# A change to a kernel

A Trainium2 kernel in Tile. Each change is traced through the code before it is run; then its result is given, and at the end why.

## The inputs

From the reference program:

~~~python
D_MODEL = 1024
BATCH = 1
SEQ = 256
DEPTH = 2
DEC_BATCH = 8
DEC_SEQ = 4
PAST_LEN = 2048
PAGE_SIZE = 128
N_EVEN = (DEPTH + 1) // 2
N_ODD = DEPTH // 2
N_SUB = 3
EPS = 1e-6
A_HEADS = 8
A_KV_HEADS = 2
A_HEAD_DIM = 64
A_GROUP = A_HEADS // A_KV_HEADS
WINDOW = 128
ROPE_THETA = 500000.0
ROT_DIM = A_HEAD_DIM // 4
B_WIDTH = D_MODEL // 2
B_BLOCKS = 8
B_BLOCK_DIM = B_WIDTH // B_BLOCKS
CONV_W = 4
RG_C = 8.0
C_HEADS = 8
C_KEY_DIM = D_MODEL // C_HEADS
C_VAL_DIM = D_MODEL // C_HEADS
C_CHUNK = 32
D_FF = ((8 * D_MODEL // 3 + 127) // 128) * 128
A_Q = A_HEADS * A_HEAD_DIM
A_KV = A_KV_HEADS * A_HEAD_DIM
EVEN_IN = A_Q + 2 * A_KV + 2 * B_WIDTH
EVEN_MIX = A_Q + B_WIDTH
C_HK = C_HEADS * C_KEY_DIM
ODD_MIX = C_HEADS * C_VAL_DIM
ODD_IN = 2 * C_HK + 2 * ODD_MIX
kernel_name = 'hybrid_swa_rglru_hgrn2_macaron_step'
~~~

The reference program's inputs, by name, type and shape:

~~~text
x_prompt: float32 [1, 256, 1024]
x_sample: float32 [8, 4, 1024]
c_prompt: float32 [1, 1024]
c_sample: float32 [8, 1024]
cache_k_win: float32 [1, 8, 128, 2, 64]
cache_v_win: float32 [1, 8, 128, 2, 64]
state_conv_rglru: float32 [1, 8, 3, 512]
state_h_rglru: float32 [1, 8, 512]
state_s_hgrn: float32 [1, 8, 8, 128, 128]
norm_pre: float32 [2, 3, 1024]
norm_post: float32 [2, 3, 1024]
ada_w: float32 [2, 3, 1024, 3072]
ada_b: float32 [2, 3, 3072]
ffn1_w_in: float32 [2, 1024, 5632]
ffn1_w_out: float32 [2, 2816, 1024]
ffn2_w_in: float32 [2, 1024, 5632]
ffn2_w_out: float32 [2, 2816, 1024]
even_w_in: float32 [1, 1024, 1792]
even_w_out: float32 [1, 1024, 1024]
attn_sinks: float32 [1, 8]
rg_conv_w: float32 [1, 4, 512]
rg_conv_b: float32 [1, 512]
rg_wa: float32 [1, 8, 64, 64]
rg_ba: float32 [1, 512]
rg_wx: float32 [1, 8, 64, 64]
rg_bx: float32 [1, 512]
rg_lambda: float32 [1, 512]
odd_w_in: float32 [1, 1024, 4096]
odd_w_out: float32 [1, 1024, 1024]
hgrn_lb_logits: float32 [2, 1024]
hgrn_gnorm: float32 [1, 128]
~~~

## The kernel

This version passes the check below. Parts that the changes do not touch are left out, as marked.

~~~python
from contextlib import ExitStack
import numpy as np
import concourse.bass as bass
import concourse.tile as tile
from concourse import mybir
from concourse._compat import with_exitstack
F32 = mybir.dt.float32
F32R = mybir.dt.float32r
I32 = mybir.dt.int32
AF = mybir.ActivationFunctionType
OP = mybir.AluOpType
AX = mybir.AxisListType
D = 1024
NT = 288
NPR = 256
NSQ = 8
TS = 4
NB = 8
FB = 22
SW = 7
PW = 316
CW = 312
X0 = 259
EPS = 1e-6
NEG = -1e30
NSUB = 6
RAW, HL, AW = 2, 5, 3
OUTER, KO = 4, 8
EV = 7.0
CV = (0.5, 1.5)
WARM = (22, 1, 4)
GAP = 0.2
KEEP = 1.5
MARG = 0.1
GAPS = (0.4, 0.3, 2.0, 0.2, 0.3)
SPARE, REST = 5, 3
NCH, NC0 = 12, 8
SPAN = (231, 95, 86, 278, 102, 285)
N_SMALL = 144 + 48 + 48 + 16 + 16 + 8 + 2 + 16 + 1 + 9 + 18
NG = NT // 4
@with_exitstack
def tile_trunk(ctx: ExitStack, tc: tile.TileContext, I: dict, O: dict):
    nc = tc.nc
    SY = nc.sync
    clk = {"t": 0.0, "dma": 0.0, "step": 0.0}
# ... lines 46 to 49 left out
    def ready(*aps):
        t = 0.0
        for ap in aps:
            t = max(t, (ap if isinstance(ap, float) else avail.get(ap.tensor.name, 0.0)) + 0.12)
        return t
    def place(e, r, c):
        q = held[e]
        while q and q[0][1] < clk["t"]:
            q.pop(0)
        i = 0
        while i < len(q) and q[i][0] < r + c:
            r = max(r, q[i][1])
            i += 1
        q.insert(i, (r, r + c))
        return r + c
    def cost(e, name, n, ins, out, kw):
        if e == "V":
            return 0.07 + n / 960
        if e == "G":
            return 0.15 + n / 475
        src = bass.MemoryType.PSUM in str(ins[0].space) if ins else False
        return (0.05 if src else 0.092) + n / 1200
    class Timed:
        def __init__(self, e, key):
            self.e, self.key = e, key
        def __getattr__(self, name):
            f = getattr(self.e, name)
            if "dma" in name:
                return f
            def call(*args, **kw):
                r = f(*args, **kw)
                self.note(name, args, kw)
                return r
            return call
        def note(self, name, args, kw):
# ... lines 85 to 88 left out
            if k == "P":
                n = out.free_size()
                start = max([clk["t"]] + [avail.get(v.tensor.name, 0.0) + 0.12 for v in ins])
                if name == "transpose":
                    c = 0.11
                elif "float32r" in str(ins[0].dtype):
                    c = n / 2400 + 0.003
                elif kw["lhsT"].free_size() <= 32:
                    c = max(n / 2400, 0.02) + 0.04
                elif n <= 64 and kw["lhsT"].free_size() == 64:
                    c = 0.085
                else:
# ... lines 101 to 108 left out
            for o in (out, kw.get("accum_out")):
                if o is not None and o.tensor.name not in parts:
                    avail[o.tensor.name] = max(end, avail.get(o.tensor.name, 0.0)) if o.tensor.name in shared else end
            clk["step"] = max(clk["step"], end)
    V, A, G, T = Timed(nc.vector, "V"), Timed(nc.scalar, "A"), Timed(nc.gpsimd, "G"), Timed(nc.tensor, "P")
    cp = ctx.enter_context(tc.tile_pool(name="cp", bufs=1))
    mp = ctx.enter_context(tc.tile_pool(name="mp", bufs=3))
    wp = ctx.enter_context(tc.tile_pool(name="wp", bufs=3))
    bp = ctx.enter_context(tc.tile_pool(name="bp", bufs=27))
    tp = ctx.enter_context(tc.tile_pool(name="tp", bufs=8))
    sp = ctx.enter_context(tc.tile_pool(name="sp", bufs=4))
    ps = ctx.enter_context(tc.tile_pool(name="ps", bufs=4, space=bass.MemoryType.PSUM))
    def flat(name, dt=F32):
        return bp.tile([128, 2 * PW], dt, tag="b", name=name)
    def dbl(name, dt=F32, w=NT):
        return flat(name, dt).rearrange("p (c t) -> p c t", c=2)[:, :, :w]
    def tmp(name, w=NT):
        return tp.tile([128, PW], F32, tag="t", name=name)[:, :w]
    def small(name, shape, tag=None, bufs=None):
        return sp.tile(shape, F32, tag=tag or "s%d" % int(np.prod(shape[1:])), name=name, bufs=bufs)
    def aux_ps(name):
        return ps.tile([128, 512], F32, tag="ps", name=name, bufs=8)
    cT = cp.tile([128, NB, 32], F32, name="cT")
    sm = cp.tile([128, N_SMALL], F32, name="sm")
    x = cp.tile([128, NB, NT], F32, name="x")
    for b in range(0, NB, 4):
        SY.dma_start(x[:, b:b + 4, :], I["xT"][:, b * NT:(b + 4) * NT].rearrange("p (b t) -> p b t", b=4))
        if b == 0:
            SY.dma_start(cT, I["cT"].rearrange("p (k m) -> p k m", k=NB))
    SY.dma_start(sm, I["small"])
    at = 0
    def take(n):
        nonlocal at
        at += n
        return sm[:, at - n:at]
    adab = take(144)
    gpre = take(48)
    gpost = take(48)
    cw = take(16)
    cb, ba, bx, lam = take(4), take(4), take(4), take(4)
    sinkp = take(8)
# ... lines 150 to 154 left out
    ident = cp.tile([128, 128], F32, name="ident")
    G.dma_start(ident, I["ident"])
    pick = cp.tile([128, 4, 128], F32, name="pick")
    mean1 = cp.tile([128, 32], F32, name="mean1")
    mean2 = cp.tile([128, 32], F32, name="mean2")
    rot = cp.tile([128, 128], F32, name="rot")
    smask2 = cp.tile([32, 2, 16], I32, name="smask2")
    ones = cp.tile([128, 128], F32, name="ones")
    V.memset(ones, 1.0)
    V.memset(mean1, 1.0 / D)
    V.memset(mean2, 2.0 / D)
    G.memset(pick, 0.0)
    for j in range(4):
        G.memset(pick[32 * j:32 * j + 1, j, :], 1.0)
    def warm(n):
        p = aux_ps("warm")[:, :128] if n else None
        for _ in range(n):
            T.matmul(p, lhsT=ones, rhs=ones, start=True, stop=True)
    warm(WARM[0])
    eps = cp.tile([128, 1], F32, name="eps")
    V.memset(eps, EPS)
    gph = cp.tile([128, 48], F32, name="gph")
    for i in range(NSUB):
        V.tensor_scalar(out=gph[:, 8 * i:8 * i + 8], in0=gpost[:, 8 * i:8 * i + 8],
                        scalar1=1.0 if i % 3 == 1 else 0.5, scalar2=None, op0=OP.mult)
    last_table = [None]
    NOSYNC = mybir.DependencyInfo(mybir.DependencyClass.NoSync, mybir.DependencyReason.DATA)
    def act(out, in_, f, **kw):
        r = A.activation(out, in_, f, **kw)
        if last_table[0] is not None:
            tc.add_manual_dep(r.ins, last_table[0], NOSYNC, reason="activation table order")
        last_table[0] = r.ins.name
        return r
    def after(r, prior):
        tc.add_manual_dep(r.ins, prior.ins.name, NOSYNC, reason="order")
        return r
    class Chain:
        def __init__(self, e):
            self.e, self.key, self.last = e, e.key, None
        def __getattr__(self, name):
            def call(*args, **kw):
                r = getattr(self.e, name)(*args, **kw)
                return self.add(r)
            return call
        def add(self, r):
            if self.last is not None:
                after(r, self.last)
            self.last = r
            return r
    sc = cT
    act(sc, cT, AF.Silu)
    sides = []
    def dma_eta(nbytes, free=0.0):
        clk["dma"] = max(clk["dma"], clk["t"] + 1.2, free + 1.2) + nbytes / 0.36e6
        return clk["dma"] + 1.0
    def side(gen, *aps):
        sides.append([max(clk["t"], ready(*aps)), gen])
    def run_sides():
        moved = True
        while moved:
            moved = False
            for e in list(sides):
                if e[0] <= clk["t"]:
                    clk["step"] = clk["t"]
                    r = next(e[1], False)
                    if r is False:
                        sides.remove(e)
                    elif r is None:
                        e[0] = clk["step"] + 0.12
                    elif isinstance(r, float):
                        e[0] = clk["t"] + r
                    else:
                        e[0] = ready(*r) + MARG
                    moved = True
                    break
    def until(*aps, gap=GAP, step=None):
        while ready(*aps) > clk["t"] + gap and (step or ada_ready()):
            if ada_ready():
                (step or ada_next)()
                run_sides()
            elif ready(*aps) > clk["t"] + KEEP:
                warm(1)
            else:
                break
    def drive(main):
        for _ in main:
            run_sides()
            split_some(1)
            ada_pace()
    def drain():
        while sides:
            run_sides()
            if sides:
                fill(min(e[0] for e in sides))
    def fill(t):
        while clk["t"] + GAP < t and ada_ready():
            ada_next()
        clk["t"] = max(clk["t"], t)
# ... lines 253 to 264 left out
    def load_to(u):
        while len(raws) <= min(u, len(units) - 1):
            raw = wp.tile([128, 2048], F32, tag="raw", name="raw", bufs=RAW)
            for o in ((0, 1024) if not raws else (0,)):
                m = 1024 if not raws else 2048
                SY.dma_start(raw[:, o:o + m], units[len(raws)][:, o:o + m])
            n = 2 * (len(raws) - RAW) + 1
            avail[raw.tensor.name] = dma_eta(1 << 20, ready(*splits[n]) if 0 <= n < len(splits) else 0.0)
            raws.append(raw)
    def split_hi(q, a):
        load_to(q // 2)
        hi = wp.tile([128, 1024], F32R, tag="hi", name="whi", bufs=HL)
        lo = wp.tile([128, 1024], F32R, tag="lo", name="wlo", bufs=HL)
        splits.append((hi, lo))
        return a.activation(hi, raws[q // 2][:, 1024 * (q % 2):1024 * (q % 2) + 1024], AF.Copy)
    def split_lo(q, v):
        hi, lo = splits[q]
        return v.tensor_tensor(out=lo, in0=raws[q // 2][:, 1024 * (q % 2):1024 * (q % 2) + 1024], in1=hi.bitcast(F32),
                               op=OP.subtract)
    def split_to(q):
        while len(splits) <= min(q, nhalf - 1):
            n = len(splits)
            a, v = split_hi(n, A), split_lo(n, V)
            if "prior" in clk:
                after(a, clk["prior"][0])
                after(v, clk["prior"][1])
    def get_w(load=True):
        q = oldest[0] = wat[0]
        wat[0] += 1
        split_to(q)
        if load:
            load_to(q // 2 + RAW)
        return splits[q]
    def split_some(steps):
        rest[0] -= steps
        if rest[0] <= 0 and len(splits) < min(oldest[0] + HL, nhalf):
            split_to(len(splits))
            rest[0] = REST
    def mm3(out, w, o, hk, first, last):
        wh, wl = w[0][:, o:o + 128], w[1][:, o:o + 128]
        T.matmul(out, lhsT=wh, rhs=hk[:, 0, :], start=first, stop=False)
        T.matmul(out, lhsT=wh, rhs=hk[:, 1, :], start=False, stop=False)
        T.matmul(out, lhsT=wl, rhs=hk[:, 0, :], start=False, stop=last)
    def proj_in(n, hk, done, first=None):
        outer = OUTER
        if first:
            wat[0], oldest[0] = outer, 0
        else:
            ws = [get_w(False) for _ in range(outer)]
            oldest[0] = wat[0] - outer
        rest[0] = SPARE
        pp = [aux_ps(f"pj{j}")[:, :NT] for j in range(outer)]
        def high(k):
            o = 128 * k
            until(h_times[k, 0], gap=GAP if k else GAPS[4], step=ada_half)
            clk["t"] = max(clk["t"], ready(h_times[k, 0]))
            for j in range(outer):
                T.matmul(pp[j], lhsT=ws[j][0][:, o:o + 128], rhs=hk[k][:, 0, :], start=k == 0, stop=False)
                T.matmul(pp[j], lhsT=ws[j][1][:, o:o + 128], rhs=hk[k][:, 0, :], start=False, stop=False)
        def low(k):
            until(h_times[k, 1], gap=GAP, step=ada_half)
            clk["t"] = max(clk["t"], ready(h_times[k, 1]))
            for j in range(outer):
                T.matmul(pp[j], lhsT=ws[j][0][:, 128 * k:128 * k + 128], rhs=hk[k][:, 1, :], start=False, stop=k == NB - 1)
        for k in range(NB):
            if first:
                first(k, pp)
            else:
                high(k)
                if k:
                    low(k - 1)
            yield
        if not first:
            low(NB - 1)
        for j in range(outer):
            done(j, pp[j])
        for j in range(outer, n):
            w = get_w()
            p = aux_ps(f"pj{j}")[:, :NT]
            until(*w)
            for k in range(NB):
                mm3(p, w, 128 * k, hk[k], k == 0, k == NB - 1)
                yield
            done(j, p)
    def proj_out(nk, hk, done, late):
        for b in range(NB):
            p = aux_ps(f"y{b}")[:, :NT]
            for k in range(nk):
                o = (b * nk + k) % 8
                if o == 0:
                    w = get_w()
                    until(*w)
                if b == 0:
                    until(hk[k])
                mm3(p, w, 128 * o, hk[k], k == 0, k == nk - 1)
                if b == NB - 1 and k == nk - 3:
                    late()
                yield
            done(b, p)
    def split_x(src, hk):
        A.activation(hk[:, 0, :], src, AF.Copy)
        V.tensor_tensor(out=hk[:, 1, :], in0=src, in1=hk[:, 0, :].bitcast(F32), op=OP.subtract)
    mods = {}
    chunks = [(i, c) for i in range(NSUB) for c in range(NCH)]
    aw = []
    ada_st = {"n": 0, "acc": None, "rate": None, "next": 0.0, "limit": 0, "half": None}
    def ada_load_to(n):
        while len(aw) <= min(n, len(chunks) - 1):
            i, c = chunks[len(aw)]
            w = wp.tile([128, 2048], F32, tag="aw", name=f"aw{i}_{c}", bufs=AW)
            SY.dma_start(w, I["w_ada"][i, c])
            avail[w.tensor.name] = t = dma_eta(1 << 20)
            aw.append((w, t))
    def mod_of(i):
        if i not in mods:
            mods[i] = (mp.tile([128, 24, 9], F32, tag="mod", name=f"mod{i}", bufs=3),
                       mp.tile([128, 8, 9], F32, tag="modA", name=f"modA{i}", bufs=3),
                       mp.tile([128, 8, 9], F32, tag="modG", name=f"modG{i}", bufs=3))
        return mods[i]
    def ada_ready():
        if ada_st["half"]:
            return True
        n = ada_st["n"]
        if n >= len(chunks) or n >= ada_st["limit"]:
            return False
        ada_load_to(n)
        return aw[n][1] <= clk["t"]
    def ada_finish(i, g, acc):
        mod, mA, mG = mod_of(i)
        if clk["t"] < clk.get("hold", 0.0):
            yield clk["hold"] - clk["t"] + 0.01
        asb = flat("asb")[:, :512]
        A.activation(asb, acc, AF.Copy)
        yield [asb]
        pt = aux_ps("adaT")
        o, nj = (16, 2) if g else (0, 4)
        for b in range(4):
            if g:
                T.matmul(pt[:, 18 * b:18 * b + 18], lhsT=asb[:, 128 * b:128 * b + 128], rhs=foldg, start=True, stop=True)
            else:
                T.transpose(pt[:, 128 * b:128 * (b + 1)], asb[:, 128 * b:128 * (b + 1)], ident)
        m = 9 if g else 32
        V.tensor_tensor(
            out=mod[:, o:o + 4 * nj, :].rearrange("p (j b) m -> p b j m", b=4),
            in0=pt[:, :4 * nj * m].rearrange("p (b j m) -> p b j m", b=4, j=nj)[:, :, :, 0:9],
            in1=adab[:, 24 * i + o:24 * i + o + 4 * nj].rearrange("p (j b) -> p b j", b=4).unsqueeze(3)
            .to_broadcast([128, 4, nj, 9]),
            op=OP.add)
        V.scalar_tensor_tensor(out=mG if g else mA, in0=mod[:, 8 + 8 * g:16 + 8 * g, :], scalar=1.0,
                               in1=(gph if g else gpre)[:, 8 * i:8 * i + 8].unsqueeze(2).to_broadcast([128, 8, 9]),
                               op0=OP.add, op1=OP.mult)
    def ada_next():
        if ada_st["half"]:
            ada_rest()
        else:
            for _ in ada_steps(1):
                pass
    def ada_half():
        if ada_st["half"]:
            ada_rest()
        else:
            ada_st["half"] = ada_steps(2)
            next(ada_st["half"])
    def ada_rest():
        for _ in ada_st["half"]:
            pass
        ada_st["half"] = None
    def ada_steps(parts):
# ... lines 433 to 437 left out
        if c in (0, NC0):
            ada_st["acc"] = aux_ps(f"ada{i}{g}")
        acc = ada_st["acc"]
        w = aw[n][0]
        m = 512 // parts
        for q in range(parts):
            if q:
                yield
            for j in range(4):
                k = 2 * (c - NC0) + j // 2 if g else c
                T.matmul(acc[32 * j:32 * j + 32, m * q:m * q + m], lhsT=sc[:, k, :],
                         rhs=w[:, 512 * j + m * q:512 * j + m * q + m],
                         start=c in (0, NC0) and q == 0, stop=c in (NC0 - 1, NCH - 1) and q == parts - 1)
        ada_load_to(n + AW)
        if c in (NC0 - 1, NCH - 1):
            side(ada_finish(i, g, acc))
    def ada_plan(goal, span):
        goal = min(goal, len(chunks))
        left = goal - ada_st["n"]
        ada_st["rate"] = span / left if left > 0 else None
        ada_st["goal"] = goal
        ada_st["limit"] = goal + NCH
        ada_st["next"] = clk["t"] + (ada_st["rate"] or 0)
    def ada_pace():
        if ada_st["rate"] and clk["t"] >= ada_st["next"] and ada_st["n"] < ada_st["goal"] and ada_ready():
            ada_next()
            ada_st["next"] += ada_st["rate"]
    def ada_need(n):
        while ada_st["n"] < n or ada_st["half"]:
            ada_next()
            run_sides()
        drain()
    def table(f):
        return act(small("tab", [128, 1]), eps, f)
    def seqs(a):
        return a[:, NPR:NT].rearrange("p (s t) -> p s t", t=TS)
    def seqb(m):
        return m[:, 1:9].unsqueeze(2).to_broadcast([128, NSQ, TS])
    def rsqrt(ms, n, name):
        u, w = tmp(name), tmp(name + "w")
        V.tensor_scalar(out=w, in0=ms, scalar1=1.0 / n, scalar2=EPS, op0=OP.mult, op1=OP.add)
        act(u, ms, AF.Abs_reciprocal_sqrt, bias=eps, scale=1.0 / n)
        V.tensor_tensor(out=w, in0=w, in1=u, op=OP.mult)
        V.scalar_tensor_tensor(out=w, in0=w, scalar=-0.5, in1=u, op0=OP.mult, op1=OP.mult)
        V.scalar_tensor_tensor(out=u, in0=w, scalar=1.5, in1=u, op0=OP.add, op1=OP.mult)
        return u
    def narrow(name):
        return small(name, [128, NG], tag="nr", bufs=8)
    def sums(out, t, first, last, m=None):
        for j in range(4):
            T.matmul(out[32 * j:32 * j + 32, :], lhsT=mean1 if m is None else m, rhs=t[:, NG * j:NG * j + NG],
                     start=first, stop=last)
    def refine(u, w, v, add=None):
        t = narrow("nt")
        if add is None:
            v.tensor_tensor(out=t, in0=w, in1=u, op=OP.mult)
        else:
            v.scalar_tensor_tensor(out=t, in0=w, scalar=add, in1=u, op0=OP.add, op1=OP.mult)
        v.scalar_tensor_tensor(out=t, in0=t, scalar=-0.5, in1=u, op0=OP.mult, op1=OP.mult)
        v.scalar_tensor_tensor(out=u, in0=t, scalar=1.5, in1=u, op0=OP.add, op1=OP.mult)
    def root(w, a, name, **kw):
        u = narrow(name)
        r = act(u, w, AF.Abs_reciprocal_sqrt, **kw)
        if a:
            a.add(r)
        return u
    def spread(u, name, gap):
        until(u, gap=gap, step=ada_half)
        p = aux_ps(name)[:, :NT]
        for j in range(4):
            T.matmul(p[:, NG * j:NG * j + NG], lhsT=pick[:, j, :], rhs=u, start=True, stop=True)
        return p
    def x_stats(prior):
        w = small("xw", [128, NG], tag="xw", bufs=2)
        clk["xw"] = w
        yield 12.0
        t0 = flat("xsq")[:, :2 * NT]
        for b in range(0, NB, 2):
            t = flat("xsq")[:, :2 * NT] if b else t0
            after(A.activation(t, x[:, b:b + 2, :].rearrange("p c t -> p (c t)"), AF.Square), prior)
            if b:
                G.tensor_tensor(out=t0, in0=t0, in1=t, op=OP.add)
        yield
        p = aux_ps("xms")[:, :NG]
        for c in range(2):
            sums(p, t0[:, NT * c:NT * c + NT], c == 0, c == 1)
        V.tensor_scalar(out=w, in0=p, scalar1=EPS, scalar2=None, op0=OP.add)
    def h_tiles():
        hp = [mp.tile([128, 2, 2, NT], F32R, tag=f"h{u}", name=f"h{u}", bufs=1) for u in range(NB // 2)]
        for t in hp:
            parts[t.tensor.name] = {}
        return hp, [hp[b // 2][:, b % 2] for b in range(NB)]
    h_times = {}
    def h_mark(b, lo):
        h_times[b, lo] = clk["end"]
    def pre(i, iv, ivx, ys, v, a, g):
        mod, mA, _ = mods[i]
        hp, hk = h_tiles()
        vt = {}
        def view(b, n, t):
            return t[:, b:b + n, :] if n > 1 else t[:, b, :]
        def wide(p, n):
            return p.unsqueeze(1).to_broadcast([128, n, NT]) if n > 1 else p
        def update(b, n):
            y, xb = ys(b, n), view(b, n, x)
            v.tensor_tensor(out=y, in0=y, in1=wide(iv, n), op=OP.mult)
            v.tensor_tensor(out=xb, in0=xb, in1=y, op=OP.add)
        def scale(b, n):
            t = dbl(f"hv{b}") if n > 1 else tmp(f"hv{b}").unsqueeze(1)
            for q in range(n):
                vt[b + q] = (t, q)
            v.tensor_tensor(out=t if n > 1 else t[:, 0, :], in0=view(b, n, x), in1=wide(ivx, n), op=OP.mult)
            ts = t[:, :, NPR:].rearrange("p b (s t) -> p b s t", t=TS)
            for m, op in ((mA, OP.mult), (mod, OP.add)):
                g.tensor_tensor(out=ts, in0=ts, in1=m[:, b:b + n, 1:9].unsqueeze(3).to_broadcast([128, n, NSQ, TS]), op=op)
            for q in range(n):
                c = b + q
                p = t[:, q, :NPR]
                a.activation(hk[c][:, 0, :NPR], p, AF.Identity, scale=mA[:, c, 0:1], bias=mod[:, c, 0:1])
                if q == 0:
                    a.activation(hp[b // 2][:, b % 2:b % 2 + n, 0, NPR:], t[:, :, NPR:], AF.Copy)
                h_mark(c, 0)
                a.activation(p, p, AF.Identity, scale=mA[:, c, 0:1], bias=mod[:, c, 0:1])
        def low(b, n):
            h = hp[b // 2][:, b % 2:b % 2 + n]
            v.tensor_tensor(out=h[:, :, 1, :], in0=vt[b][0], in1=h[:, :, 0, :].bitcast(F32), op=OP.subtract)
            for q in range(n):
                h_mark(b + q, 1)
        update(0, 1)
        scale(0, 1)
        update(1, 1)
        scale(1, 1)
        low(0, 1)
        update(2, 2)
        scale(2, 2)
        low(1, 1)
        update(4, 2)
        scale(4, 2)
        low(2, 2)
        update(6, 2)
        scale(6, 2)
        low(4, 2)
        low(6, 2)
        return hk
    def pre_first():
        mod, mA, _ = mod_of(0)
        hp, hk = h_tiles()
        adab1 = cp.tile([128, 8], F32, name="adab1")
        V.tensor_scalar(out=adab1, in0=adab[:, 8:16], scalar1=1.0, scalar2=None, op0=OP.add)
        dv, da, dg = Chain(V), Chain(A), Chain(G)
        blocks, asb, vt = {}, {}, {}
        def ada_block(c):
            blocks[c] = wp.tile([128, 2048], F32, tag="aw", name=f"awf{c}", bufs=AW)
            SY.dma_start(blocks[c], I["w_ada"][0, c])
            avail[blocks[c].tensor.name] = dma_eta(1 << 20)
        def ada(c):
            acc = aux_ps(f"adaf{c}")[:, :256]
            for k in range(NB):
                j = k % 4
                T.matmul(acc[32 * j:32 * j + 32, :], lhsT=sc[:, k, :], rhs=blocks[c][:, 256 * k:256 * k + 256],
                         start=k < 4, stop=k >= 4)
            if c + AW < NB:
                ada_block(c + AW)
            if c == 0:
                load_to(1)
            if c + AW == NB - 1:
                load_to(2)
            asb[c] = tmp("asf", 256)
            da.activation(asb[c], acc, AF.Copy)
        def turn(c):
            pt = aux_ps("adaT")
            for q in range(2):
                T.matmul(pt[:, 9 * q:9 * q + 9], lhsT=asb[c][:, 128 * q:128 * q + 128], rhs=fold, start=True, stop=True)
            dv.tensor_scalar(out=mA[:, c, :], in0=pt[:, 9:18], scalar1=adab1[:, c:c + 1], scalar2=gpre[:, c:c + 1],
                             op0=OP.add, op1=OP.mult)
            dv.tensor_scalar(out=mod[:, c, :], in0=pt[:, 0:9], scalar1=adab[:, c:c + 1], scalar2=None, op0=OP.add)
        def scale(c):
            vt[c] = tmp(f"hv{c}")
            dv.tensor_tensor(out=vt[c], in0=x[:, c, :], in1=clk["ivx"], op=OP.mult)
        def shape(c):
            ts, p = seqs(vt[c]), vt[c][:, :NPR]
            for m, op in ((mA, OP.mult), (mod, OP.add)):
                dg.tensor_tensor(out=ts, in0=ts, in1=seqb(m[:, c, :]), op=op)
            da.activation(hk[c][:, 0, :NPR], p, AF.Identity, scale=mA[:, c, 0:1], bias=mod[:, c, 0:1])
            da.activation(hk[c][:, 0, NPR:], vt[c][:, NPR:], AF.Copy)
            h_mark(c, 0)
            da.activation(p, p, AF.Identity, scale=mA[:, c, 0:1], bias=mod[:, c, 0:1])
        def low(c):
            dv.tensor_tensor(out=hk[c][:, 1, :], in0=vt[c], in1=hk[c][:, 0, :].bitcast(F32), op=OP.subtract)
            h_mark(c, 1)
        def begin():
            w = small("xw", [128, NG], tag="xw", bufs=2)
            clk["xw"] = w
            da.add(table(AF.Abs_reciprocal_sqrt))
            p = aux_ps("xms")[:, :NG]
            for b in range(0, NB, 2):
                t = flat("xsq")[:, :2 * NT]
                xb = x[:, b:b + 2, :].rearrange("p c t -> p (c t)")
                if b % 4 == 0:
                    da.activation(t, xb, AF.Square)
                else:
                    dv.tensor_tensor(out=t, in0=xb, in1=xb, op=OP.mult)
                for c in range(2):
                    sums(p, t[:, NT * c:NT * c + NT], b + c == 0, b + c == NB - 1)
            dv.tensor_scalar(out=w, in0=p, scalar1=EPS, scalar2=None, op0=OP.add)
            u = root(w, da, "xiv")
            refine(u, w, dv)
            ada(0)
            warm(WARM[1])
            turn(0)
            clk["ivx"] = spread(u, "xivb", 99.0)
            split_hi(0, da)
            warm(WARM[2])
            scale(0)
            shape(0)
            split_lo(0, dv)
            scale(1)
        def step(k, pp):
            if k == 0:
                begin()
            elif k + 1 < NB:
                ada(k + 1)
            o = 512 * (k % 2)
            wh, wl = splits[k // 2]
            clk["t"] = max(clk["t"], ready(h_times[k, 0]))
            def mms(w, q):
                for j in range(4):
                    T.matmul(pp[j], lhsT=w[:, o + 128 * j:o + 128 * j + 128], rhs=hk[k][:, q, :],
                             start=k == 0 and q == 0 and w is wh, stop=k == NB - 1 and q == 1)
            mms(wh, 0)
            if 0 < k < NB - 1:
                turn(k + 1)
            mms(wl, 0)
            if k == 0:
                ada(1)
            low(k)
            if k % 2 == 0 and k < 6:
                split_hi(k // 2 + 1, da)
                split_lo(k // 2 + 1, dv)
            if k + 2 < NB:
                scale(k + 2)
            clk["t"] = max(clk["t"], ready(h_times[k, 1]))
            mms(wh, 1)
            if k == 0:
                turn(1)
            if k + 1 < NB:
                shape(k + 1)
            if k == NB - 1:
                da.add(table(AF.Silu))
                clk["prior"] = (da.last, dv.last)
                ada_st["n"] = NC0
                ada_plan(NCH + NC0, SPAN[0])
                tick = small("tick", [128, 1], tag="tick", bufs=1)
                clk["pool"] = G.tensor_copy(tick, mA[:, NB - 1, 0:1])
        ada_block(0)
        load_to(0)
        for c in range(1, AW):
            ada_block(c)
        aw.extend([None] * NC0)
        return hk, step
    def out_proj(i, nk, hk):
        mG = mods[i][2]
        final = i == NSUB - 1
        quads = []
        ss = tp.tile([128, 3, NT], F32, tag="yss", name="yss", bufs=1)
        st = {}
        ns = 1 if final else 3
        dv, da, dg = Chain(V), Chain(A), Chain(G)
        def ys(b, n=1):
            q = quads[b // 4][:, b % 4 // 2]
            return q[:, b % 2, :] if n == 1 else q
        def done(b, p):
            v, a = (dv, da) if b == NB - 1 else (V, A)
            ts = [ss[:, q, :] if b == 0 else tmp(f"ysq{q}") for q in range(ns)]
            a.activation(ts[0], p, AF.Square)
            if b % 4 == 0:
                quads.append(mp.tile([128, 2, 2, NT], F32, tag=f"h{2 + b // 4}", name=f"yg{b}", bufs=1))
            y = ys(b)
            pp, g = p[:, :NPR], mG[:, b, 0:1]
            def prompt():
                a.activation(y[:, :NPR], pp, AF.Copy, scale=g)
            def sample():
                v.tensor_tensor(out=seqs(y), in0=seqs(p), in1=seqb(mG[:, b, :]), op=OP.mult)
            if b < NB - 1 or final:
                prompt()
                sample()
                if not final:
                    v.tensor_tensor(out=ts[1], in0=x[:, b, :], in1=y, op=OP.mult)
                    a.activation(ts[2], y, AF.Square)
            else:
                def rest():
                    ysm = y[:, NPR:]
                    v.tensor_tensor(out=ts[1][:, NPR:], in0=x[:, b, NPR:], in1=ysm, op=OP.mult)
                    a.activation(ts[2][:, :NPR], pp, AF.Square, scale=g)
                    a.activation(ts[2][:, NPR:], ysm, AF.Square)
                    prompt()
                st["rest"] = rest
                v.scalar_tensor_tensor(out=ts[1][:, :NPR], in0=pp, scalar=g, in1=x[:, b, :NPR], op0=OP.mult, op1=OP.mult)
                sample()
            if 0 < b < NB - 2:
                for q in range(ns):
                    e = V if q == 1 else G
                    e.tensor_tensor(out=ss[:, q, :], in0=ss[:, q, :], in1=ts[q], op=OP.add)
            st[b] = ts
        def late():
            if not final:
                ada_need(NCH * (i + 1) + NC0)
            st["y"] = aux_ps("yms")[:, :NG]
            acc = [ss[:, q, :] for q in range(ns)]
            sums(st["y"], acc[0], True, False)
            sums(st["y"], st[NB - 2][0], False, False)
            if not final:
                st["x"] = aux_ps("xyms")
                for t in (acc, st[NB - 2]):
                    for q in (1, 2):
                        sums(st["x"][:, NG * (q - 1):NG * q], t[q], t is acc and q == 1, False, mean2 if q == 1 else None)
        drive(proj_out(nk, hk, done, late))
        until(st[NB - 1][0], gap=GAPS[0], step=ada_half)
        sums(st["y"], st[NB - 1][0], False, True)
        u = root(st["y"], da, "yiv", bias=eps)
        if not final:
            st["rest"]()
        refine(u, st["y"], dv, EPS)
        if not final:
            until(st[NB - 1][1], gap=GAPS[1], step=ada_half)
            sums(st["x"][:, 0:NG], st[NB - 1][1], False, False, mean2)
            until(st[NB - 1][2], gap=GAPS[1], step=ada_half)
            sums(st["x"][:, NG:2 * NG], st[NB - 1][2], False, True)
        if final:
            iv = spread(u, "yivb", GAPS[2])
            ivs = tp.tile([128, NT], F32, tag="ivs", name="yivs", bufs=1)
            def mult(b, e):
                y = ys(b)
                e.tensor_tensor(out=y, in0=y, in1=ivs if e is dg else iv, op=OP.mult)
            def add(b, e):
                e.tensor_tensor(out=x[:, b, :], in0=x[:, b, :], in1=ys(b), op=OP.add)
            da.activation(ivs, iv, AF.Copy)
            for b in (0, 2):
                for f in (mult, add):
                    f(b, dv)
                    f(b + 1, dv)
            for f, b, e in ((mult, 5, dg), (mult, 4, dv), (mult, 6, dg), (add, 4, dv), (add, 6, dg), (add, 5, dv),
                            (mult, 7, dg), (add, 7, dg)):
                f(b, e)
            for b, n in ((0, 2), (2, 2), (6, 1), (4, 1), (7, 1), (5, 1)):
                SY.dma_start(O["x"][:, b * NT:(b + n) * NT], x[:, b:b + n, :].rearrange("p b t -> p (b t)"))
            return None
        r = narrow("xv")
        dv.tensor_tensor(out=r, in0=st["x"][:, NG:2 * NG], in1=u, op=OP.mult)
        dv.tensor_tensor(out=r, in0=st["x"][:, 0:NG], in1=r, op=OP.add)
        dv.tensor_tensor(out=r, in0=r, in1=u, op=OP.mult)
        dv.tensor_tensor(out=r, in0=r, in1=clk["xw"], op=OP.add)
        ux = root(r, da, "xiv")
        refine(ux, r, dv)
        iv = spread(u, "yivb", GAPS[2])
        ivx = spread(ux, "xivb", GAPS[3])
        hk = pre(i + 1, iv, ivx, ys, dv, da, dg)
        clk["busy"] = clk["end"]
        da.add(table(AF.Sigmoid if i % 3 == 0 else AF.Silu))
        clk["prior"] = (da.last, dv.last)
        clk["hold"] = clk["busy"]
        if i < NSUB - 2:
            side(x_stats(da.last))
        return hk
    def ffn(hk, first=None):
        g2 = []
        st = {}
        def done(j, p):
            if j % 2 == 0:
                s = tmp("fs")
                act(s, p, AF.Silu)
                st["s"] = s
            else:
                m = st["s"]
                V.tensor_tensor(out=m, in0=m, in1=p, op=OP.mult)
                t = dbl(f"mh{j}", F32R)
                split_x(m, t)
                g2.append(t)
        drive(proj_in(2 * FB, hk, done, first))
        if first:
            softplus_neg()
            lower_bound()
        table(AF.Abs_reciprocal_sqrt)
        return g2
    sp8 = cp.tile([128, 4], F32, name="sp8")
    sp16 = cp.tile([128, 4], F32, name="sp16")
    def softplus_neg():
        n, e, z, z2, acc = [cp.tile([128, 4], F32, name=f"sp_{q}") for q in "nezqa"]
        V.tensor_scalar(out=n, in0=lam, scalar1=-1.0, scalar2=None, op0=OP.mult)
        V.tensor_tensor(out=e, in0=n, in1=lam, op=OP.max)
        act(e, e, AF.Exp, scale=-1.0)
        V.tensor_scalar(out=z, in0=e, scalar1=2.0, scalar2=None, op0=OP.add)
        V.reciprocal(z, z)
        V.tensor_tensor(out=z, in0=z, in1=e, op=OP.mult)
        V.tensor_tensor(out=z2, in0=z, in1=z, op=OP.mult)
        V.memset(acc, 2.0 / 19)
        for q in range(17, 0, -2):
            V.tensor_tensor(out=acc, in0=acc, in1=z2, op=OP.mult)
            V.tensor_scalar(out=acc, in0=acc, scalar1=2.0 / q, scalar2=None, op0=OP.add)
        V.tensor_tensor(out=acc, in0=acc, in1=z, op=OP.mult)
        V.tensor_scalar(out=n, in0=n, scalar1=0.0, scalar2=None, op0=OP.max)
        V.tensor_tensor(out=acc, in0=acc, in1=n, op=OP.add)
        V.tensor_scalar(out=sp8, in0=acc, scalar1=-8.0, scalar2=None, op0=OP.mult)
        V.tensor_scalar(out=sp16, in0=acc, scalar1=-16.0, scalar2=None, op0=OP.mult)
    def rope(p, dst, cos, sin, after=None):
        xs = tmp("rx")
        A.activation(xs, p, AF.Copy)
        yield
        pr = aux_ps("rp")[:, :NT]
        T.matmul(pr, lhsT=rot, rhs=xs, start=True, stop=True)
        V.tensor_tensor(out=dst, in0=xs, in1=cos, op=OP.mult)
        V.tensor_tensor(out=xs, in0=pr, in1=sin, op=OP.mult)
        V.tensor_tensor(out=dst, in0=dst, in1=xs, op=OP.add)
        if after:
            after()
    def transposes(src, cols, name):
        pt = aux_ps(name)
        for c, (o, n) in enumerate(cols):
            T.transpose(pt[:n, 128 * c:128 * (c + 1)], src[:, o:o + n], ident)
        return pt
    TOK3 = [(0, 128), (128, 128), (256, 32)]
    def token_major(src, name):
        pt = transposes(src, TOK3, name)
        t = flat(name)[:, :384]
        A.activation(t[:, :256], pt[:, :256], AF.Copy)
        A.activation(t[:32, 256:], pt[:32, 256:384], AF.Copy)
        return t
    def groups(t, o):
        return t[:, o:o + SW * NSQ].rearrange("p (s g) -> p s g", g=SW)
    def softmax_rows(pss, mask, hg, nk, sink, name):
        s = flat(name)[:, :hg * nk].rearrange("p (h k) -> p h k", h=hg)
        V.scalar_tensor_tensor(out=s, in0=pss, scalar=0.125, in1=mask.unsqueeze(1).to_broadcast([128, hg, nk]),
                               op0=OP.mult, op1=OP.add)
        mx = small("mx", [128, hg])
        V.tensor_reduce(out=mx, in_=s, axis=AX.X, op=OP.max)
        V.tensor_tensor(out=mx, in0=mx, in1=sink, op=OP.max)
        V.tensor_scalar(out=mx, in0=mx, scalar1=-1.0, scalar2=None, op0=OP.mult)
# ... lines 875 to 878 left out
        V.tensor_tensor(out=es, in0=sink, in1=mx, op=OP.add)
        act(es, es, AF.Exp)
        V.tensor_tensor(out=den, in0=den, in1=es, op=OP.add)
        V.reciprocal(den, den)
        V.tensor_tensor(out=s, in0=s, in1=den.unsqueeze(2).to_broadcast([128, hg, nk]), op=OP.mult)
        return s
    def even_mixer(hk):
        kch = [flat(f"kc{c}") for c in range(2)]
        vch = [flat(f"vc{c}") for c in range(2)]
        hst = small("hst", [128, 4, NSQ], tag="hst", bufs=1)
        def load(dst, src):
            after(G.dma_start(dst, src), clk["pool"])
# ... lines 891 to 924 left out
        def v_side(p):
            A.activation(vv, p, AF.Copy)
            yield
            vts["t"] = token_major(vv, "vt")
            G.dma_start(O["v_new"], vv[:, 128:288])
# ... lines 930 to 1002 left out
        def attention():
            yield qq
            op1 = aux_ps("pv1")
            side(att_prompt(1, 0, op1, False))
            yield EV
            side(att_prompt(1, 2, op1, True))
            yield EV
            side(att_prompt(0, 0, aux_ps("pv0"), True))
            yield EV
            side(att_sample())
# ... lines 1013 to 1095 left out
    lb = cp.tile([128, 8], F32, name="lb")
    oml = cp.tile([128, 8], F32, name="oml")
    def lower_bound():
        m, e0, e1 = [cp.tile([128, 8], F32, name=f"lb_{q}") for q in "mab"]
        l0, l1 = lbl[:, 0:8], lbl[:, 8:16]
        V.tensor_tensor(out=m, in0=l0, in1=l1, op=OP.max)
        V.tensor_tensor(out=e0, in0=l0, in1=m, op=OP.subtract)
        V.tensor_tensor(out=e1, in0=l1, in1=m, op=OP.subtract)
        act(e0, e0, AF.Exp)
        act(e1, e1, AF.Exp)
        V.tensor_tensor(out=m, in0=e0, in1=e1, op=OP.add)
        V.reciprocal(m, m)
        V.tensor_tensor(out=e0, in0=e0, in1=m, op=OP.mult)
        V.tensor_tensor(out=e1, in0=e1, in1=m, op=OP.mult)
        V.tensor_tensor(out=lb, in0=e0, in1=e1, op=OP.add)
        V.tensor_tensor(out=lb, in0=lb, in1=e0, op=OP.subtract)
        V.tensor_scalar(out=oml, in0=lb, scalar1=-1.0, scalar2=1.0, op0=OP.mult, op1=OP.add)
    ended = set()
    def halves(t, n, half):
        return t[:, :, :n].rearrange("p a (n c h) -> p a n c h", c=2, h=half)
    def tree(p, Fp, Kp, Qp, vt, lmask, sel, osb):
        acc = dbl("acc")
# ... lines 1118 to 1123 left out
            d = aux_ps("dg")
# ... lines 1125 to 1132 left out
        V.tensor_tensor(out=Qp, in0=Qp, in1=Fp, op=OP.mult)
# ... lines 1134 to 1136 left out
        for l in range(1, 8):
# ... lines 1138 to 1153 left out
            Tn = tmp("Tn").rearrange("p (a n) -> p a n", a=2) if l != 2 else \
                tp.tile([128, 2, 72], F32, tag="T2", name="T2", bufs=2)
# ... lines 1156 to 1218 left out
    def tree_states(p, Kp, Qp, S0, T2, vt, xs_):
# ... lines 1220 to 1229 left out
        V.tensor_tensor(out=ks[64:96], in0=pk[64:96, :256], in1=ks[64:96].bitcast(F32), op=OP.subtract)
# ... lines 1231 to 1242 left out
        for a in range(2):
            vh = tp.tile([128, PW], F32R, tag="t", name="vh")[:, :128]
# ... lines 1245 to 1262 left out
    def v_token(p, out):
        vs = flat("vs")[:, :384]
        A.activation(vs[:, :256], p[:, :256], AF.Copy)
        A.activation(vs[:, 256:].rearrange("p (j t) -> p j t", j=4), p[:, 256:288].unsqueeze(1).to_broadcast([128, 4, 32]), AF.Copy)
        yield
        pt = aux_ps("vtp")
        for c in range(3):
            T.transpose(pt[:, 128 * c:128 * (c + 1)], vs[:, 128 * c:128 * (c + 1)], ident)
        t = flat("vt")[:, :384]
        A.activation(t, pt[:, :384], AF.Copy)
        out.append(t)
# ... lines 1274 to 1311 left out
        def gated(q, g, out):
            while q // 2 not in ended:
                yield 1.0
            o = osb[q // 2][:, q % 2, :]
            V.tensor_tensor(out=o, in0=o, in1=g, op=OP.mult)
            split_x(o, out)
# ... lines 1318 to 1337 left out
def _prepare(a):
    f32 = np.float32
    def blocks(w, cols):
        k, n = w.shape
        return np.ascontiguousarray(w.reshape(k // 128, 128, n // cols, cols).transpose(2, 1, 0, 3))
    def feat(v):
        return v.reshape(-1, 128).T
# ... lines 1345 to 1363 left out
    def units(w):
        b = blocks(w, 128)
        n = b.shape[0]
        return b.reshape(n // 2, 2, 128, -1).transpose(0, 2, 1, 3).reshape(n // 2, 128, -1)
# ... lines 1368 to 1402 left out
    pos = np.concatenate([np.arange(NPR), np.tile(2048 + np.arange(TS), NSQ)]).astype(f32)
# ... lines 1404 to 1423 left out
    def level(n, l):
        half = 1 << l
        t = np.array([u for u in range(n) if (u // half) % 2])
        s = np.arange(n)
        return ((s[:, None] // (2 * half) == t[None, :] // (2 * half)) & ((s[:, None] // half) % 2 == 0)).astype(np.int32)
# ... lines 1429 to 1436 left out
_OUTS = {"x": (128, NB * NT), "rg": (128, 144), "k_old": (128, NSQ, 124), "v_old": (124, NSQ, 128),
         "k_new": (128, 160), "v_new": (128, 160), "s_p": (8, 128, 128),
         "s_s": (8, 128, 1024)}
def kernel(**inputs):
# ... lines 1441 to 1444 left out
    ins = {k: nc.dram_tensor(f"in_{k}", v.shape, mybir.dt.from_np(v.dtype), kind="ExternalInput").ap()
           for k, v in arrays.items()}
    outs = {k: nc.dram_tensor(f"out_{k}", s, F32, kind="ExternalOutput").ap() for k, s in _OUTS.items()}
# ... lines 1448 to 1469 left out
~~~

## The check

Each version is built for the chip and then run in the instruction-level simulator with its race detector on. The run must end, and the outputs must be finite and agree with the reference within bounds. A version can fail by a data race, a semaphore race, a deadlock, NaN or inf, wrong values, a read of memory that it has not written, or a refusal by the build. The simulator fills memory that was never written with NaN and refuses most reads of bytes that still belong to an earlier tile. Tile gives a tile its slot at its first write; tiles of one tag take their slots in the order in which the code first writes them, while other ready work may be reordered; a deadlock over slots is found when the kernel is built.

## Change 1, to the kernel above

~~~diff
--- before.py
+++ after.py
@@ -131,10 +131,9 @@
     cT = cp.tile([128, NB, 32], F32, name="cT")
     sm = cp.tile([128, N_SMALL], F32, name="sm")
     x = cp.tile([128, NB, NT], F32, name="x")
+    SY.dma_start(cT, I["cT"].rearrange("p (k m) -> p k m", k=NB))
     for b in range(0, NB, 4):
         SY.dma_start(x[:, b:b + 4, :], I["xT"][:, b * NT:(b + 4) * NT].rearrange("p (b t) -> p b t", b=4))
-        if b == 0:
-            SY.dma_start(cT, I["cT"].rearrange("p (k m) -> p k m", k=NB))
     SY.dma_start(sm, I["small"])
     at = 0
     def take(n):
@@ -174,9 +173,10 @@
     eps = cp.tile([128, 1], F32, name="eps")
     V.memset(eps, EPS)
     gph = cp.tile([128, 48], F32, name="gph")
-    for i in range(NSUB):
-        V.tensor_scalar(out=gph[:, 8 * i:8 * i + 8], in0=gpost[:, 8 * i:8 * i + 8],
-                        scalar1=1.0 if i % 3 == 1 else 0.5, scalar2=None, op0=OP.mult)
+    def half_gains():
+        for i in range(NSUB):
+            V.tensor_scalar(out=gph[:, 8 * i:8 * i + 8], in0=gpost[:, 8 * i:8 * i + 8],
+                            scalar1=1.0 if i % 3 == 1 else 0.5, scalar2=None, op0=OP.mult)
     last_table = [None]
     NOSYNC = mybir.DependencyInfo(mybir.DependencyClass.NoSync, mybir.DependencyReason.DATA)
     def act(out, in_, f, **kw):
@@ -392,7 +392,7 @@
     def ada_finish(i, g, acc):
         mod, mA, mG = mod_of(i)
         if clk["t"] < clk.get("hold", 0.0):
-            yield clk["hold"] - clk["t"] + 0.01
+            yield clk["hold"] - clk["t"] + 3.0
         asb = flat("asb")[:, :512]
         A.activation(asb, acc, AF.Copy)
         yield [asb]
@@ -511,13 +511,14 @@
         w = small("xw", [128, NG], tag="xw", bufs=2)
         clk["xw"] = w
         yield 12.0
-        t0 = flat("xsq")[:, :2 * NT]
+        acc = tp.tile([128, 3, NT], F32, tag="yss", name="xss", bufs=1)
+        t0 = acc.rearrange("p c t -> p (c t)")[:, :2 * NT]
         for b in range(0, NB, 2):
             t = flat("xsq")[:, :2 * NT] if b else t0
             after(A.activation(t, x[:, b:b + 2, :].rearrange("p c t -> p (c t)"), AF.Square), prior)
             if b:
                 G.tensor_tensor(out=t0, in0=t0, in1=t, op=OP.add)
-        yield
+        yield 40.0
         p = aux_ps("xms")[:, :NG]
         for c in range(2):
             sums(p, t0[:, NT * c:NT * c + NT], c == 0, c == 1)
@@ -583,8 +584,7 @@
         mod, mA, _ = mod_of(0)
         hp, hk = h_tiles()
         adab1 = cp.tile([128, 8], F32, name="adab1")
-        V.tensor_scalar(out=adab1, in0=adab[:, 8:16], scalar1=1.0, scalar2=None, op0=OP.add)
-        dv, da, dg = Chain(V), Chain(A), Chain(G)
+        dv, da = Chain(V), Chain(A)
         blocks, asb, vt = {}, {}, {}
         def ada_block(c):
             blocks[c] = wp.tile([128, 2048], F32, tag="aw", name=f"awf{c}", bufs=AW)
@@ -598,8 +598,8 @@
                          start=k < 4, stop=k >= 4)
             if c + AW < NB:
                 ada_block(c + AW)
-            if c == 0:
-                load_to(1)
+                if c == 0:
+                    load_to(1)
             if c + AW == NB - 1:
                 load_to(2)
             asb[c] = tmp("asf", 256)
@@ -617,7 +617,7 @@
         def shape(c):
             ts, p = seqs(vt[c]), vt[c][:, :NPR]
             for m, op in ((mA, OP.mult), (mod, OP.add)):
-                dg.tensor_tensor(out=ts, in0=ts, in1=seqb(m[:, c, :]), op=op)
+                dv.tensor_tensor(out=ts, in0=ts, in1=seqb(m[:, c, :]), op=op)
             da.activation(hk[c][:, 0, :NPR], p, AF.Identity, scale=mA[:, c, 0:1], bias=mod[:, c, 0:1])
             da.activation(hk[c][:, 0, NPR:], vt[c][:, NPR:], AF.Copy)
             h_mark(c, 0)
@@ -628,7 +628,6 @@
         def begin():
             w = small("xw", [128, NG], tag="xw", bufs=2)
             clk["xw"] = w
-            da.add(table(AF.Abs_reciprocal_sqrt))
             p = aux_ps("xms")[:, :NG]
             for b in range(0, NB, 2):
                 t = flat("xsq")[:, :2 * NT]
@@ -639,6 +638,8 @@
                     dv.tensor_tensor(out=t, in0=xb, in1=xb, op=OP.mult)
                 for c in range(2):
                     sums(p, t[:, NT * c:NT * c + NT], b + c == 0, b + c == NB - 1)
+            da.add(table(AF.Abs_reciprocal_sqrt))
+            dv.tensor_scalar(out=adab1, in0=adab[:, 8:16], scalar1=1.0, scalar2=None, op0=OP.add)
             dv.tensor_scalar(out=w, in0=p, scalar1=EPS, scalar2=None, op0=OP.add)
             u = root(w, da, "xiv")
             refine(u, w, dv)
@@ -652,11 +653,10 @@
             shape(0)
             split_lo(0, dv)
             scale(1)
+            half_gains()
         def step(k, pp):
             if k == 0:
                 begin()
-            elif k + 1 < NB:
-                ada(k + 1)
             o = 512 * (k % 2)
             wh, wl = splits[k // 2]
             clk["t"] = max(clk["t"], ready(h_times[k, 0]))
@@ -665,23 +665,24 @@
                     T.matmul(pp[j], lhsT=w[:, o + 128 * j:o + 128 * j + 128], rhs=hk[k][:, q, :],
                              start=k == 0 and q == 0 and w is wh, stop=k == NB - 1 and q == 1)
             mms(wh, 0)
+            mms(wl, 0)
+            low(k)
             if 0 < k < NB - 1:
                 turn(k + 1)
-            mms(wl, 0)
-            if k == 0:
-                ada(1)
-            low(k)
-            if k % 2 == 0 and k < 6:
-                split_hi(k // 2 + 1, da)
-                split_lo(k // 2 + 1, dv)
-            if k + 2 < NB:
-                scale(k + 2)
+                shape(k + 1)
             clk["t"] = max(clk["t"], ready(h_times[k, 1]))
             mms(wh, 1)
             if k == 0:
+                ada(1)
                 turn(1)
-            if k + 1 < NB:
-                shape(k + 1)
+                shape(1)
+            if k + 2 < NB:
+                ada(k + 2)
+                scale(k + 2)
+            if k % 2 == 0 and k < 6:
+                split_hi(k // 2 + 1, da)
+            elif k < 6:
+                split_lo(k // 2 + 1, dv)
             if k == NB - 1:
                 da.add(table(AF.Silu))
                 clk["prior"] = (da.last, dv.last)
@@ -754,6 +755,11 @@
         drive(proj_out(nk, hk, done, late))
         until(st[NB - 1][0], gap=GAPS[0], step=ada_half)
         sums(st["y"], st[NB - 1][0], False, True)
+        added = []
+        if final:
+            for b in range(4):
+                added.append(aux_ps(f"xo{b}")[:, :NT])
+                T.matmul(added[b], lhsT=ident, rhs=x[:, b, :], start=True, stop=False)
         u = root(st["y"], da, "yiv", bias=eps)
         if not final:
             st["rest"]()
@@ -766,20 +772,24 @@
         if final:
             iv = spread(u, "yivb", GAPS[2])
             ivs = tp.tile([128, NT], F32, tag="ivs", name="yivs", bufs=1)
-            def mult(b, e):
-                y = ys(b)
-                e.tensor_tensor(out=y, in0=y, in1=ivs if e is dg else iv, op=OP.mult)
-            def add(b, e):
-                e.tensor_tensor(out=x[:, b, :], in0=x[:, b, :], in1=ys(b), op=OP.add)
-            da.activation(ivs, iv, AF.Copy)
-            for b in (0, 2):
-                for f in (mult, add):
-                    f(b, dv)
-                    f(b + 1, dv)
-            for f, b, e in ((mult, 5, dg), (mult, 4, dv), (mult, 6, dg), (add, 4, dv), (add, 6, dg), (add, 5, dv),
-                            (mult, 7, dg), (add, 7, dg)):
-                f(b, e)
-            for b, n in ((0, 2), (2, 2), (6, 1), (4, 1), (7, 1), (5, 1)):
+            def mult(b, n):
+                y = ys(b, n)
+                dv.tensor_tensor(out=y, in0=y, in1=iv.unsqueeze(1).to_broadcast([128, n, NT]) if n > 1 else iv, op=OP.mult)
+            for b in (0, 2, 4):
+                mult(b, 2)
+                if b == 0:
+                    da.activation(ivs, iv, AF.Copy)
+                    y = ys(7)
+                    dg.tensor_tensor(out=y, in0=y, in1=ivs, op=OP.mult)
+                    dg.tensor_tensor(out=x[:, 7, :], in0=x[:, 7, :], in1=y, op=OP.add)
+                if b < 4:
+                    for q in (b, b + 1):
+                        T.matmul(added[q], lhsT=ident, rhs=ys(q), start=False, stop=True)
+                        da.activation(x[:, q, :], added[q], AF.Copy)
+            dv.tensor_tensor(out=x[:, 4:6, :], in0=x[:, 4:6, :], in1=ys(4, 2), op=OP.add)
+            mult(6, 1)
+            dv.tensor_tensor(out=x[:, 6, :], in0=x[:, 6, :], in1=ys(6), op=OP.add)
+            for b, n in ((0, 2), (7, 1), (2, 2), (4, 2), (6, 1)):
                 SY.dma_start(O["x"][:, b * NT:(b + n) * NT], x[:, b:b + n, :].rearrange("p b t -> p (b t)"))
             return None
         r = narrow("xv")
~~~

### Trace

1. The hunks, in order.
   - The `cT` load moves ahead of both `x` loads on `SY`.
   - The `gph` loop becomes `half_gains()`.
   - The hold delay in `ada_finish` goes from 0.01 to 3.0.
   - `x_stats` accumulates in `xss` (tag `yss`, bufs=1) instead of a `b` tile, and yields 40.0 before its sums.
   - `pre_first`: `adab1` is written on `dv` in `begin`; `dg` goes away; `load_to(1)` is nested; the sample scaling moves to `dv`; the table load moves after the squares; the steps are reordered.
   - `out_proj`, final only: four PSUM tiles `xo0..3` take x through `ident`, then y, and are copied into `x`. Blocks 4 to 7 are added on V and G. The output DMAs are regrouped.

2. `cT`: read later by `act(sc, cT, AF.Silu)`. Tile orders the read after the DMA's completion. Only the load order changes.

3. Is `gph` written before its first read? Its printed reader is `ada_finish` with g set. `begin()` ends with `half_gains()`, called in `step(0)`. The sides that run `ada_finish` arise in `ada_steps`. `pre_first` uses its own `ada(c)`, and `ada_plan` is called only at k = 7. Writer precedes reader.

4. `adab1`: `dv.tensor_scalar(out=adab1, ...)` is traced in `begin` before `turn(0)`, which is the first to read `adab1[:, c:c + 1]`. In `pre_first`, `dg` appeared only in `shape`, now `dv`, so no dangling name remains.

5. Do the reordered steps have every value they use?
   - `begin`: ada(0), turn(0), spread, split_hi(0), scale(0), shape(0), split_lo(0), scale(1).
   - k=0: wh, wl on `hk[0]`; low(0); `mms(wh, 1)`; ada(1), turn(1), shape(1); ada(2), scale(2); split_hi(1).
   - k=1: `h_times[1, 0]` exists from shape(1). low(1), turn(2) with `asb[2]`, shape(2) with `vt[2]`; ada(3), scale(3); split_lo(1).
   - k=2: `splits[1]` has both parts. low(2), turn(3), shape(3), ada(4), scale(4), split_hi(2).
   - k=5: turn(6), shape(6), ada(7), scale(7), split_lo(3), needed at k=6.
   - k=6: turn(7), shape(7). k=7: no turn, no ada; low(7), last stop on `wh, q == 1`.

   Each of the eight blocks gets ada, turn, scale, shape, low once, in that order, and four splits are made, matching `wat[0] = outer` = 4.

6. Can the weight slots lock? `raw` has 2. `load_to(2)` runs when c + 3 == 7, so in ada(4), at k=2. It reuses raw 0, whose readers are splits 0 and 1; the last, split_lo(1), was traced at k=1. The third raw therefore follows all readers. `load_to(1)` at c=0 still satisfies `c + AW < NB`, since 3 < 8. The `aw` loads 3 to 7 each follow the matmuls of the block they replace, three earlier.

7. Can the `dv` and `da` chains cross? Edges of a chain point from earlier to later in trace order, data dependencies do too, and the table edges follow `last_table`. The moved `table` comes after Silu and before `root`. No backward edge appears. `t` slots: at the end of step k, `hv` of k+1 and k+2 and `asf` of k+2 are live, well under 8. PSUM: four `pp`, `xivb` until scale(7), one `adaf` and one `adaT` make seven of 8.

8. In `shape`, V multiplies `ts` in place with a broadcast of `mA`, both SBUF. ScalarE then reads p and the sample columns, and `low` reads after the in-place Identity. Tile tracks these, including the same-engine dependence for which the Trainium skill warns the drain is not a fence. `clk["pool"]` still gets its G copy of `mA`, after `dv`'s last turn.

9. `ada_finish`: the hold is tested once, then execution proceeds after a longer delay. Could mods be missing? `late` calls `ada_need`, which ends with `drain()`, before `pre(i + 1)` uses them. The accumulator's bank stays held about 3 us more of modelled time, near the start of a sub-block, where four `pp` banks are open; the next accumulator and a transpose bank still fit.

10. Can `xss` and `ss` lock the single `yss` slot?
    - `xss` is first written 12 us or more after the previous `out_proj` ended; the old `ss` was last read in its `late`, already traced.
    - The next `ss` takes its slot at `done(0)`'s Square. That must be traced after `xss`'s last read, about 52 us into the sub-block. If it came first, `ss` would wait on a sum queued later.
    - In an FFN, `proj_in` has 44 columns of 24 matmuls, about 1056 × 0.12 = 127 us. Clear.
    - The even mixer follows i = 0: 14 columns give about 41 us of projection alone; SPAN gives 95 for the sub-block, of which `proj_out` takes about 192 × 0.12 = 23. About 70 us remain, over 52.
    - The odd mixer has 32 columns, about 92 us.
    - The ends of the mixers are left out, so whether they drain is unseen; the printed sizes favour an early read.

11. In `x_stats`, `t0` is a 576-element view of 864, written by Square at b=0, added to by G in SBUF, then read by `sums`. `xw` is written by the final V op; `out_proj` reads it after `late`'s drain. x itself changes only in the following `pre`, after that.

12. Final path: does `added[b]` accumulate correctly? Each `aux_ps` tile is its own 2 KiB bank; 288 fp32 is 1152 bytes. The `start=True` matmul clears and overwrites with x; the later `start=False` one adds y. The Trainium skill's warning about a second start clearing another group's bits needs a shared bank, and none is shared. Live banks: four `xo`, `yms`, y7, then `xivb`; seven, with one left for a `warm`, and `yms` and y7 free soon.

13. Operands: `mult` has y in SBUF and `iv` in PSUM, one PSUM input. G takes `ivs`, SBUF. `ys(b, 2)` is [128, 2, 288], matching the broadcast `iv`. ScalarE copies `added[q]` to `x[:, q]` after both matmuls; Tile orders the write after PE's read of x. `ident.T @ x` is x in fp32.

14. Coverage: y 0-1, 2-3, 4-5 by pairs, 6 on V, 7 on G: each scaled once. x 0-3 via PSUM, 4-5 and 6 on V, 7 on G: each added once. DMAs (0,2), (7,1), (2,2), (4,2), (6,1) cover all eight, each following its writer.

15. Weighing: every printed read has its writer first and no bank or slot is overcommitted in the printed code. The riskiest access is `xss` in the single `yss` slot; by the step 10 timing, 52 us falls before `done(0)`, by about 18 us in the tightest sub-block. The forecast is a pass, with a small remaining chance of a slot deadlock there.

Verdict before the run: it passes the check (chance of passing: 83 in 100).

### Result

The version passed the check. It also gave the right result on a Trainium2 chip.

## Why change 1 passed

A near version read memory that it had not written, or went out of bounds:

~~~text
RuntimeError: Attempt to read data for sbuf tensor gph_126 (id: 17) accessed memory that's uninitialized
~~~

From that version to this one:

~~~diff
--- before.py
+++ after.py
@@ -654,4 +654,5 @@
             split_lo(0, dv)
             scale(1)
+            half_gains()
         def step(k, pp):
             if k == 0:
@@ -825,5 +826,4 @@
         drive(proj_in(2 * FB, hk, done, first))
         if first:
-            half_gains()
             softplus_neg()
             lower_bound()
~~~

The place most easily broken is the deferred write of `gph`. `half_gains` is now only defined early, so the tile is unwritten until the call. Its printed reader is in `ada_finish`: `in1=(gph if g else gpre)[:, 8 * i:8 * i + 8]`.

The call at the end of `begin()` keeps it right. `begin()` is traced in `step` at k = 0. `ada_plan(NCH + NC0, SPAN[0])` comes at k = 7 with `ada_st["n"] = NC0`, and before it `limit` 0 keeps `ada_ready` false. So no `ada_finish` can be traced before the gains.

The near version called `half_gains()` after `drive(proj_in(2 * FB, hk, done, first))`. From k = 7 `drive` paces chunks 8 to 11, at 231 / 12 = 19.25 us each. Chunk 11 queues `ada_finish(0, 1, acc)` while the remaining 40 columns are still being traced, so its read precedes the write. The message names `gph_126` as uninitialized; the reader is likely that instruction, since the message does not name it.

The deciding rule, from the code and the message: Tile orders accesses as traced, so a write traced after a read cannot feed it.

The trace in hindsight. The forecast was right. Step 3 decided it: the call in `begin()` precedes the only `ada_plan` of `pre_first`, at k = 7.

Step 12 is false in "then xivb": the final path spreads `"yivb"` only; the count of seven stands.

Step 5 is false in "in that order": `scale(k + 2)` is traced in step k and `turn(k + 2)` only in step k + 1, and `scale(1)` in `begin()` precedes `ada(1)`. This does no harm, since `scale` reads only `x` and `clk["ivx"]`, and `shape` still follows both.

Step 10 rested on a guess. In "SPAN gives 95 for the sub-block" the 95 stands in the printed `SPAN`, but only the use of `SPAN[0]` is shown; the margin of 18 us is therefore unproved. Its other counts hold: 12 + 40 = 52, 44 × 24 = 1056, 8 × 8 × 3 = 192.

The pass settles that the single `yss` slot does not deadlock the build and that the eight PSUM banks suffice.

To carry over. When an initializing write is moved into a helper called later, find each traced reader, including side generators that a pacing loop starts, and check that the call is traced before the earliest of them can be.
